# A change to a kernel

A Trainium2 kernel in raw Bass. Each change is traced through the code before it is run; then its result is given, and at the end why.

## The inputs

From the reference program:

~~~python
D_MODEL = 1024
BATCH = 1
SEQ = 256
DEPTH = 1
SSD_INNER = 2 * D_MODEL
SSD_HEAD_DIM = 64
SSD_HEADS = SSD_INNER // SSD_HEAD_DIM
SSD_GROUPS = 8
SSD_HEADS_PER_GROUP = SSD_HEADS // SSD_GROUPS
SSD_STATE = 128
SSD_CONV = 4
SSD_CHUNK = 128
SSD_CONV_DIM = SSD_INNER + 2 * SSD_GROUPS * SSD_STATE
SC_WIDTH = D_MODEL
SC_KERNEL = 3
N_EXPERTS = 64
TOP_K = 8
N_EXPERT_GROUPS = 8
TOPK_EXPERT_GROUPS = 4
D_EXPERT = 256
ROUTED_SCALE = 2.5
MOE_BLOCK = 128
LN_EPS = 1e-5
RMS_EPS = 1e-5
ALPHA = (2.0 * DEPTH) ** 0.25
BETA = (8.0 * DEPTH) ** -0.25
_IN_SIZES = (SSD_INNER, SSD_CONV_DIM, SSD_HEADS, SC_WIDTH, SC_WIDTH, SC_WIDTH, D_MODEL, D_MODEL)
IN_COLS = int(sum(_IN_SIZES))
IN_SPLITS = [int(v) for v in np.cumsum(_IN_SIZES)[:-1]]
DEPTH_2 = 2
HEAD_DIM = 64
FOX_HEADS = 8
FOX_WIDTH = FOX_HEADS * HEAD_DIM
POOL_GROUPS = 4
POOL_WINDOWS = (2, 4, 8, 16)
POOL_WIDTH = D_MODEL - FOX_WIDTH
POOL_GROUP_DIM = POOL_WIDTH // POOL_GROUPS
Q_BLOCK = 128
DECAY_LORA = 64
def setup_inputs(seed=0):
    out = dict(first_inputs(seed))
    for name, value in second_inputs(seed + 1).items():
        if name != "x":
            out[name + "_2"] = value
    return out
def setup_inputs(seed=0):
    import zlib
    import numpy as np
    out = dict(_drawn_inputs(seed))
    spreads = {}
    factors = {'ssd_conv_b': 8.0,
     'ssd_D': 7.569,
     'ssd_norm_w': 2.861,
     'hy_q_gain_2': 4.024,
     'hy_k_gain_2': 4.089,
     'rw_k_k_2': 6.462,
     'rw_ln_b_2': 6.932}
    for name, (base, spread) in spreads.items():
        noise = np.random.default_rng([zlib.crc32(name.encode()), seed]).standard_normal(out[name].shape)
        drawn = base * np.exp(spread * noise) if base else spread * noise
        out[name] = __import__('jax').numpy.asarray(drawn.astype(out[name].dtype))
    for name, factor in factors.items():
        out[name] = (out[name] * factor).astype(out[name].dtype)
    return out
~~~

## The kernel

This version passes the check below. Parts that the changes do not touch are left out, as marked.

~~~python
from contextlib import ExitStack
import concourse.bass as bass
from concourse import mybir
F32 = mybir.dt.float32
F32R = mybir.dt.float32r
I32 = mybir.dt.int32
ALU = mybir.AluOpType
ACT = mybir.ActivationFunctionType
AX_X = mybir.AxisListType.X
P = 128
T = 256
NT = T // P
# ... lines 13 to 18 left out
HD = 64
# ... lines 20 to 36 left out
SLOTS = 6
TW = 2048
# ... lines 39 to 176 left out
def build(nc, a, out, dbg=None):
    with ExitStack() as ctx:
        ring_at = (nc.sbuf_base + 31) // 32 * 32
        ring = ctx.enter_context(nc.sbuf_tensor("ring", [P, SLOTS, TW], F32))
        ring_lo = nc.alloc_sbuf_tensor_at("ring_lo", [P, SLOTS, TW], F32R, offset=ring_at)
        arena_at = (nc.sbuf_base + 31) // 32 * 32
        arena = ctx.enter_context(nc.sbuf_tensor("arena", [P, 16 * TW], F32))
# ... lines 184 to 193 left out
        small = ctx.enter_context(nc.sbuf_tensor("small", [P, 520], F32))
        ps = ctx.enter_context(nc.psum_tensor("ps", [P, BANKS, 512], F32))
        sems = {}
        def sem(name):
            if name not in sems:
                sems[name] = ctx.enter_context(nc.semaphore(name))
            return sems[name]
        def buf(i, n=1):
            return arena[:, i * TW:(i + n) * TW]
# ... lines 203 to 206 left out
        def feat(ap):
            return ap.rearrange("p (c t) -> p c t", t=T)
# ... lines 209 to 218 left out
        def sml(name, n, off=0):
            at = small_at[name] + off
            return small[:, at:at + n]
        gates = sml("G", 2 * (EXPERTS + 1))
        ident, le, gt, ones = const("ident"), const("le"), const("gt"), const("ones")
# ... lines 224 to 232 left out
        def pb(stage, i):
            return ps[:, bank(stage, i), :]
        def claim(pe, stage, i):
            if use(stage, i):
                pe.wait_ge(sem(f"ps_read{bank(stage, i)}"), use(stage, i))
        def filled(mm, stage, i):
            mm.then_inc(sem(f"ps_full{bank(stage, i)}"), 1)
        def full(eng, stage, i):
            eng.wait_ge(sem(f"ps_full{bank(stage, i)}"), use(stage, i) + 1)
        def read(ins, stage, i):
            ins.then_inc(sem(f"ps_read{bank(stage, i)}"), 1)
        def was_read(eng, stage, i):
            eng.wait_ge(sem(f"ps_read{bank(stage, i)}"), use(stage, i) + 1)
        def modulated(eng, stage, half):
            was_read(eng, stage, 4 * half + 3)
# ... lines 248 to 252 left out
        def slot(stage, i):
            return (TILES[stage] + i) % SLOTS
        def loaded(pe, stage, i, rounds=0):
            pe.wait_ge(sem(f"w_loaded{slot(stage, i)}"), ((TILES[stage] + i) // SLOTS + 1 + rounds) * 16)
        def used(mm, stage, i):
            mm.then_inc(sem(f"w_used{slot(stage, i)}"), 1)
        def splits(stage, i, rounds=0):
            s, n = slot(stage, i), i // SLOTS + 1
            for name, width in TILE_STAGES:
                if name == stage:
                    break
                if name in SPLIT:
                    n += sum((TILES[name] + m) % SLOTS == s for m in range(width))
            return n + rounds
        class Steps:
            def __init__(self, eng, order):
                self.eng, self.order, self.counts = eng, order, {}
            def __call__(self, ins, name=None):
                name = name or self.order
                self.counts[name] = self.counts.get(name, 0) + 1
                ins.then_inc(sem(name), 1)
                self.eng.wait_ge(sem(name), self.counts[name])
            def read(self, ins, stage, i):
                ins.then_inc(sem(f"ps_read{bank(stage, i)}"), 1)
                self.eng.wait_ge(sem(f"ps_read{bank(stage, i)}"), use(stage, i) + 1)
        for s in range(SLOTS):
            sem(f"w_loaded{s}")
            sem(f"w_used{s}")
            sem(f"w_hi{s}")
            sem(f"w_split{s}")
        block = ctx.enter_context(nc.Block())
        x = tok(buf(2))
        h_tok = tok(buf(3))
        hT = feat(buf(4))
        mod_gate = buf(1)[:, 0:D]
        c_cols = buf(1)[:, D:D + 256].rearrange("p (k m) -> p k m", m=32)
# ... lines 289 to 294 stand in the diff
        scv = feat(buf(11))
        ga, gb = feat(buf(12)), feat(buf(13))
        b14, b15 = buf(14), buf(15)
        ssdp = b15[:, 0:456]
        rows1 = b15[:, 456:616]
        router_w = b15[:, 616:1128].rearrange("p (k e) -> p k e", e=EXPERTS)
        xs_tok = buf(3, 2).rearrange("p (t n) -> p t n", t=NT)
        y_q = buf(3, 2).rearrange("p (q n) -> p q n", n=HPG * HD)
        b_tok = buf(0)[:, 0:D].rearrange("p (g n) -> p g n", n=STATE)
# ... lines 304 to 318 left out
        rt_scores, biased, picked, gsel, part_no, unit = (pairs_of(b14[:, 128 * i:128 * (i + 1)]) for i in range(6))
# ... lines 320 to 349 left out
        def ring_set(s):
            return ring[:, ring_sets[s]:ring_sets[s] + 2, :].rearrange("p s n -> p (s n)")
        gu_w = [ring_set(0), buf(9, 2), buf(7, 2), ring_set(3), buf(5, 2), spare.rearrange("p s n -> p (s n)")]
        dn_w = [ring[:, 5, :], buf(11), buf(12), ring[:, 2, :], buf(13), twin[:, 0:TW]]
# ... lines 354 to 368 left out
        hT_hi, hT_lo = feat(rbuf(4)), feat(rbuf(13))
        y_hi, y_lo = feat(rbuf(9, 2)), feat(rbuf(7, 2))
        scv_hi, scv_lo = feat(rbuf(5)), feat(rbuf(11))
        h1_lo = feat(rbuf(3))
        w_hi = [rbuf(i) for i in (9, 10, 11, 12, 7, 8)]
        high3 = [high[:, 0, :], high[:, 1, :], twin_r[:, :]]
        def hi_of(stage, i):
            return w_hi[slot(stage, i)] if stage in ("ffn0", "ffn1") else high3[(TILES[stage] + i) % 3]
# ... lines 377 to 384 left out
        pooledT, catT = feat(buf(12)[:, 0:D]), feat(buf(13))
# ... lines 386 to 388 left out
        variant = [feat(buf(6)), feat(buf(7))]
        variant_hi, variant_lo = [feat(rbuf(11)), feat(rbuf(12))], [feat(rbuf(6)), feat(rbuf(7))]
        shifted = feat(buf(5))
# ... lines 392 to 401 left out
        bTf, kTf = feat(buf(11)), feat(buf(12))
# ... lines 403 to 420 left out
        def _(sp):
            def tile(n):
                if n >= SLOTS:
                    sp.wait_ge(sem(f"w_used{n % SLOTS}"), n // SLOTS)
                sp.dma_start(ring[:, n % SLOTS, :], a["weights"][n]).then_inc(sem(f"w_loaded{n % SLOTS}"), 16)
# ... lines 426 to 442 left out
            if dbg:
                for i, (name, ap) in enumerate(dbg):
                    src = {"arena": arena[:], "small": small[:]}[name]
                    sp.dma_start(ap, src).then_inc(sem("dbg"), 16)
                    sp.wait_ge(sem("dbg"), 16 * (i + 1))
        @block.gpsimd
        def _(pool):
            def row(dst, src):
# ... lines 451 to 458 stand in the diff
            row(rows1, a["rows1"]).then_inc(sem("params1_in"), 16)
            pool.dma_start(sml("p2", 84), a["p2_params"]).then_inc(sem("params1_in"), 16)
            pool.dma_start(route, a["route"]).then_inc(sem("params1_in"), 16)
            def rest_of_tiles(stage, n, first=0):
                for i in range(first, n):
                    s = slot(stage, i)
                    pool.wait_ge(sem(f"w_hi{s}"), splits(stage, i))
                    pool.tensor_tensor(ring_lo[:, s, :], ring[:, s, :], hi_of(stage, i).bitcast(F32),
                                       ALU.subtract).then_inc(sem(f"w_split{s}"), 1)
# ... lines 468 to 595 left out
        def _(pe):
            late = []
            def carry(mm):
                if late:
                    mm.then_inc(sem(late.pop(0)), 1)
                return mm
            def used_late(stage, i):
                late.append(f"w_used{slot(stage, i)}")
            def split(stage, i, rounds=0):
                pe.wait_ge(sem(f"w_split{slot(stage, i)}"), splits(stage, i, rounds))
            def three(dst, lhs, stage, tile, cols, start, stop):
                hi, lo = lhs
                w, rest = hi_of(stage, tile)[:, cols], ring_lo[:, slot(stage, tile), cols]
# ... lines 609 to 623 stand in the diff
                                             tile + half, slice((k % 4) * 512, (k % 4 + 1) * 512),
                                             k == 0, k == KC - 1)
                            if k == 4 * half and t == 0:
                                carry(head)
                        if half:
                            filled(mm, stage, unit + t)
                    if not half:
                        used(mm, stage, tile)
                used_late(stage, tile + 1)
            def feat_sum(stage, unit, tile, parts, cols, ready=None):
                claim(pe, stage, unit)
                dst = pb(stage, unit)[:, 0:T]
                hi, lo = parts
                count = hi.shape[1]
                for k in range(count):
                    if ready:
                        ready(k)
                    w, rest = hi_of(stage, tile)[:, cols(k)], ring_lo[:, slot(stage, tile), cols(k)]
                    head = pe.matmul(dst, w, hi[:, k, :], start=(k == 0), stop=False)
                    pe.matmul(dst, w, lo[:, k, :], start=False, stop=False)
                    mm = pe.matmul(dst, rest, hi[:, k, :], start=False, stop=(k == count - 1))
                    if k == 0:
                        carry(head)
                filled(mm, stage, unit)
            def product_feat(stage, parts, unit, tile):
                split(stage, tile)
                for c in range(2):
                    feat_sum(stage, unit + c, tile, parts, lambda k: slice(k * 256 + c * P, k * 256 + (c + 1) * P))
                used_late(stage, tile)
            def small_product(stage, unit, dst, pairs):
                claim(pe, stage, unit)
                for n, (lhs, rhs) in enumerate(pairs):
                    mm = pe.matmul(dst, lhs, rhs, start=(n == 0), stop=(n == len(pairs) - 1))
                    if n == 0 and len(pairs) > 1:
                        carry(mm)
                filled(mm, stage, unit)
            def stack(stage, w, m, parts, turned=None):
                claim(pe, stage, 0)
                groups = P // m
                for n in range(2 * KC):
# ... lines 664 to 666 left out
                    mm = pe.matmul(pb(stage, 0)[g * m:(g + 1) * m, 0:T], w[:, k, :], parts[n % 2][:, k, :].bitcast(F32),
                                   start=(n < groups), stop=(n >= 2 * KC - groups), skip_group_check=True)
                    if n == 0:
                        carry(mm)
                filled(mm, stage, 0)
# ... lines 672 to 675 left out
            def turn(stage, unit, blocks):
                claim(pe, stage, unit)
                for n, src in enumerate(blocks):
                    mm = pe.transpose(pb(stage, unit)[0:src.shape[1], n * P:n * P + src.shape[0]], src, ident)
                    if n == 0 and len(blocks) > 1:
                        carry(mm)
                filled(mm, stage, unit)
            def turn_all(stage, src, chunks):
                for i in range(chunks // 2):
                    turn(stage, i, [src[:, t, (2 * i + c) * P:(2 * i + c + 1) * P] for c in range(2) for t in range(NT)])
            def turn_tile(stage, t):
                for i in range(4):
                    if t == 0:
                        claim(pe, stage, i)
# ... lines 690 to 747 left out
                def step(e, j, rounds=0, first=False, second=False):
                    warm = not first or before > 0
                    gate_up(e, j, rounds, 0, warm, turned=first and TURNED[stage])
                    if not first:
                        turn_hidden(e - 1, 1, warm)
                        down(e - 1, down_tile(j - 1), rounds, 0, second, False)
                    gate_up(e, j, rounds, 1, warm)
                    turn_hidden(e, 0, warm)
                    if not first:
                        down(e - 1, down_tile(j - 1), rounds, 1, second, False)
# ... lines 758 to 782 left out
            def count_tokens():
# ... lines 784 to 791 left out
                for t in range(NT):
                    mm = pe.matmul(count_col, picked[:, t, :], ones[:, 0:1], start=(t == 0), stop=(t == NT - 1),
                                   skip_group_check=True)
                mm.then_inc(sem("slots"), 1)
            def rank_experts(k):
                if k == 2:
                    pe.wait_ge(sem("marks"), 2)
                    pe.matmul(rank_sums, ones[0:EXPERTS, :], ranked, start=True, stop=True,
                              skip_group_check=True).then_inc(sem("slots"), 1)
                if k == 4:
                    pe.wait_ge(sem("marks"), 3)
                    pe.matmul(upto_col, le[0:EXPERTS, 0:EXPERTS], extra, start=True, stop=True,
                              skip_group_check=True).then_inc(sem("slots"), 1)
                if k == 7:
# ... lines 806 to 808 left out
                    pe.matmul(owner_sums, ones[0:EXPERTS, :], owned, start=True, stop=True,
                              skip_group_check=True).then_inc(sem("slots"), 1)
            def routed():
# ... lines 812 to 843 left out
                def down(i):
# ... lines 845 to 847 left out
                    for n in range(2):
# ... lines 849 to 856 left out
                        filled(mm, "moe", mu("y", i, n))
                def combine(i):
# ... lines 859 to 861 left out
                    for t in range(NT):
                        for n in range(2):
                            for part in (y_high, y_low):
                                mm = pe.matmul(ps[:, 2 * t + n, :], places_of[:, i % 2, tokens(t)],
                                               part[:, i % 2, n * 512:(n + 1) * 512], start=False,
                                               stop=(i == STEPS - 1), skip_group_check=True)
                    mm.then_inc(sem("combined"), 1)
                def slot_table(dst, mark):
                    for q in range(16):
                        mm = pe.matmul(dst, token_mark[:, q, :], mark[:, q, :], start=(q == 0), stop=(q == 15),
                                       skip_group_check=True)
                        if q == 0:
                            carry(mm)
# ... lines 875 to 893 left out
            def partial(stage, u):
                claim(pe, stage, 2 * u)
                dst = pb(stage, 2 * u)
                for k in range(KC):
                    if k % 4 == 0:
                        loaded(pe, stage, 2 * u + k // 4)
                    group = slice(32 * (k % 4), 32 * (k % 4) + 32)
                    mm = pe.matmul(dst[group, :], c_cols[:, k, :],
                                   ring[:, slot(stage, 2 * u + k // 4), (k % 4) * 512:(k % 4 + 1) * 512],
                                   start=(k < 4), stop=(k >= 4), skip_group_check=True)
                    if k == 0:
                        carry(mm)
                    if k == 3:
                        used(mm, stage, 2 * u)
                        for half in range(2):
                            r = ADA_ROWS[stage] + 2 * u + half
                            pe.matmul(dst[32 * half:32 * half + 32, 256 * half:256 * half + 256],
                                      ident[0:24, r:r + 1].to_broadcast([24, 32]), ada_bias, start=False, stop=False,
                                      skip_group_check=True)
                filled(mm, stage, 2 * u)
                used_late(stage, 2 * u + 1)
            def spread_sum(stage, u):
                was_read(pe, stage, 2 * u)
                small_product(stage, 2 * u + 1, pb(stage, 2 * u + 1), [(ones, ada_parts[:, u % 2, :])])
            def modulation(stage):
                partial(stage, 0)
                for u in range(1, 4):
                    partial(stage, u)
                    spread_sum(stage, u - 1)
# ... lines 923 to 941 stand in the diff
                product_feat("xbc", (hT_hi, h1_lo), 2 * n, n)
                if n == 0:
                    stack_sums("dt", const("sum4", HEADS), HEADS)
            for n in range(12):
                product_feat("sc", (hT_hi, h1_lo), 2 * n, n)
            pe.wait_ge(sem("dA_ready"), 1)
            dA = sml("dA", 64).rearrange("p (t h) -> p t h", t=NT)
            small_product("dec", 0, pb("dec", 0)[:, 0:HEADS], [(gt, dA[:, 0, :])])
            small_product("dec", 1, pb("dec", 1)[:, 0:HEADS], [(le, dA[:, 1, :])])
            for n in range(8):
                product_feat("gates", (hT_hi, h1_lo), 2 * n, n)
# ... lines 953 to 963 left out
            for q in range(16):
# ... lines 965 to 969 left out
                claim(pe, "ssd", 4 * q + 2)
                for h in range(HPG):
                    pe.matmul(pb("ssd", 4 * q + 2)[:, h * HD:(h + 1) * HD], ssd_s[:, q % 2, h, :],
                              ssd_xdt[:, q % 2, h * HD:(h + 1) * HD], start=(h == 0), stop=False, skip_group_check=True)
                pe.wait_ge(sem("ssd_skip"), q + 1)
                filled(pe.matmul(pb("ssd", 4 * q + 2)[:, 0:256], ident, y_part[:, q % 2, :], start=False, stop=True,
                                 skip_group_check=True), "ssd", 4 * q + 2)
# ... lines 977 to 986 left out
            partial("gate1a", 0)
            spread_sum("gate1a", 0)
            pe.wait_ge(sem("scv_lo"), 1)
            for n in range(4):
                product_feat("sc_out", (scv_hi, scv_lo), 2 * n, n)
                if n == 2:
                    partial("gate1b", 0)
            spread_sum("gate1b", 0)
# ... lines 995 to 998 left out
            for j in range(8):
                split("ssd_out", j)
                feat_sum("ssd_out", j, j, (y_hi, y_lo), lambda k: slice(k * P, (k + 1) * P),
                         ready=None if j else lambda k: was_read(pe, "yT", k // 2))
                used_late("ssd_out", j)
            pe.wait_ge(sem("lo_w_o"), 8)
            for u in range(2):
                product_tok("w_o", (hT_hi, hT_lo), 2 * u, 2 * u)
            modulation("ada2")
# ... lines 1008 to 1027 left out
            for u in range(5):
# ... lines 1029 to 1031 left out
                if u == 3:
                    pe.wait_ge(sem("qk_ready"), 1)
                    for i in range(4):
                        src = (q_tok, k_tok)[i // 2]
# ... lines 1036 to 1100 left out
            for u in range(2):
                product_tok("rw_r", (variant_hi[0], variant_lo[0]), 2 * u, 2 * u,
                            quarter_ready=lambda q: pe.wait_ge(sem("variant_lo"), q + 1))
            for n, stage in ((1, "rw_k"), (2, "rw_v")):
                for u in range(2):
                    product_tok(stage, (variant_hi[n % 2], variant_lo[n % 2]), 2 * u, 2 * u,
                                ready=lambda half: pe.wait_ge(sem("variant_lo"), 2 * n + half + 3))
# ... lines 1108 to 1151 left out
            def unit(kind, q, i=0):
# ... lines 1153 to 1241 left out
            def chain(c):
                t, at = c // 2, by64(c % 2)
                dst = unit("s", c)
                for h in range(RW_H):
                    p, j, cols = h // 2, h % 2, slice(h * HD, (h + 1) * HD)
                    out = dst[by64(j), p * HD:(p + 1) * HD]
                    pe.matmul(out, b_hat[at, t, cols], u_rw[at, t, cols], start=(p == 0), stop=False,
                              skip_group_check=True)
                    mm = pe.matmul(out, k_hat[at, t, cols], v_rw[at, t, cols], start=False, stop=(c == 0),
                                   skip_group_check=True)
# ... lines 1252 to 1322 left out
        def _(act):
# ... lines 1324 to 1331 left out
            def scaled_feat(stage, dst, gain, first, end):
                for i in range(first, end):
                    full(act, stage, i)
                    for c in range(2):
                        ins = fn(dst[:, 2 * i + c, :], pb(stage, i)[:, c * T:(c + 1) * T], ACT.Copy,
                                 scale=gain[:, 2 * i + c:2 * i + c + 1])
                        step(ins) if c == 0 else step.read(ins, stage, i)
            def round_tile(stage, i, rounds=0, turn=False):
                loaded(act, stage, i, rounds)
                s = slot(stage, i)
                if turn or (stage not in ("ffn0", "ffn1", "moe") and i >= 3):
                    act.wait_ge(sem(f"w_used{slot(stage, i - 3)}"), (TILES[stage] + i - 3) // SLOTS + 1)
                fn(hi_of(stage, i), ring[:, s, :], ACT.Copy).then_inc(sem(f"w_hi{s}"), 1)
# ... lines 1345 to 1351 left out
            def hT_parts(stage, gain=None):
                for i in range(4):
                    full(act, stage, i)
                    if gain is None:
                        fn(rbuf(4)[:, i * 512:(i + 1) * 512], pb(stage, i), ACT.Copy).then_inc(sem("hT_hi"), 1)
                    else:
                        for c in range(2):
                            fn(hT_hi[:, 2 * i + c, :], pb(stage, i)[:, c * T:(c + 1) * T], ACT.Copy,
                               scale=gain[:, 2 * i + c:2 * i + c + 1]).then_inc(sem("hT_hi"), 1)
# ... lines 1361 to 1368 left out
            def centred_rows(t):
                scales[0] += 1
                act.wait_ge(sem("scale_ready"), scales[0])
                fn(x[:, t, :], x[:, t, :], ACT.Identity, bias=sml("ms", 1, t),
                   scale=sml("rs", 1, t)).then_inc(sem("scaled"), 1)
            def scaled_rows(shifted=False):
                scales[0] += 1
                act.wait_ge(sem("scale_ready"), scales[0])
                if shifted:
                    ins = fn(h_tok[:, 0, :], x[:, 0, :], ACT.Identity, bias=sml("ms", 1), scale=sml("rs", 1))
                else:
                    ins = fn(h_tok[:, 0, :], x[:, 0, :], ACT.Copy, scale=sml("rs", 1))
                ins.then_inc(sem("scaled"), 1)
# ... lines 1382 to 1388 left out
            def experts(stage):
# ... lines 1390 to 1393 left out
                def hidden(e, t, warm=True):
# ... lines 1395 to 1397 left out
                    fn(hidT_hi[:, t, :], ps[:, 6 + t, 0:T], ACT.Copy).then_inc(sem(f"hidT_hi{t}"), 1)
                def one(e, j, rounds=0, first=False, second=False, last=False):
                    if not last:
                        round_tile(stage, gate_up_tile(j + 1, 0), rounds)
                        round_tile(stage, gate_up_tile(j + 1, 1), rounds)
                    elif stage in NEXT:
                        round_tile(NEXT[stage], 0)
                        round_tile(NEXT[stage], 1)
# ... lines 1406 to 1408 left out
                    round_tile(stage, down_tile(j, last), rounds)
# ... lines 1410 to 1425 left out
            def routed():
                def x_half(i):
# ... lines 1428 to 1430 left out
                    read(fn(x_cols[:, 0:4, :], pb("moe", mu("x", i, 0)).rearrange("p (k n) -> p k n", n=P),
                            ACT.Copy), "moe", mu("x", i, 0))
                def y_rounded(i):
                    if i >= 2:
                        act.wait_ge(sem("combined"), i - 1)
                    for n in range(2):
                        full(act, "moe", mu("y", i, n))
                        fn(y_high[:, i % 2, n * 512:(n + 1) * 512], pb("moe", mu("y", i, n)),
                           ACT.Copy).then_inc(sem("y_high"), 1)
                x_half(0)
                for i in range(STEPS):
# ... lines 1442 to 1452 left out
                    read(fn(hid_cols[:, i % 2, :, :], pb("moe", mu("hid", i))[:, 0:256].rearrange(
                        "p (f n) -> p f n", f=2), ACT.Copy), "moe", mu("hid", i))
                round_tile("hy_in", 0)
                y_rounded(STEPS - 1)
                round_tile("hy_in", 1)
            def partial_sums(stage, *us):
                for u in us:
                    full(act, stage, 2 * u)
                    if u >= 2:
                        full(act, stage, 2 * u - 3)
                    step.read(fn(ada_parts[:, u % 2, :], pb(stage, 2 * u), ACT.Copy, scale=1.0 / 32), stage, 2 * u)
# ... lines 1464 to 1472 stand in the diff
            def round_until(tile):
                while rounded[0] <= min(tile + 3, TILES["sc_out"] + 1 - TILES["z"]):
                    round_tile("z", rounded[0])
                    rounded[0] += 1
            def projection_tile(stage, unit):
                return TILES[stage] - TILES["z"] + unit // 2
            for i in range(8):
                round_until(i // 2 * 2 + 1)
# ... lines 1481 to 1493 left out
            for j in range(8):
# ... lines 1495 to 1498 left out
                step.read(fn(conv_acc[:, j % 2, :], pb("sc", 3 * j)[:, 0:T], ACT.Copy), "sc", 3 * j)
# ... lines 1500 to 1508 left out
            for i in range(0, 8, 2):
                full(act, "xsT", i)
                step.read(fn(xs_tok[:, i // 4, i % 4 * 512:(i % 4 + 1) * 512], pb("xsT", i), ACT.Copy), "xsT", i)
# ... lines 1512 to 1517 left out
            def skip(q):
# ... lines 1519 to 1521 left out
                for h in range(HPG):
                    ins = fn(y_part[:, q % 2, h * HD:(h + 1) * HD],
                             xs_tok[:, t, g * 256 + h * HD:g * 256 + (h + 1) * HD], ACT.Copy,
                             scale=row1("D", HEADS)[:, g * HPG + h:g * HPG + h + 1])
                ins.then_inc(sem("ssd_skip"), 1)
# ... lines 1527 to 1530 left out
            for q in range(16):
# ... lines 1532 to 1535 left out
                if 1 <= q <= 8:
                    full(act, "ssd", 4 * q - 1)
                    step.read(fn(ssd_state[:, q - 1, :], pb("ssd", 4 * q - 1)[:, 0:256], ACT.Copy), "ssd", 4 * q - 1)
                if q == 11:
                    round_tile("sc_out", 2, turn=True)
                if q == 13:
                    was_read(act, "ssd", 4 * (GROUPS - 1) + 2)
                    fn(rbuf(5), buf(11), ACT.Copy).then_inc(sem("scv_hi"), 1)
# ... lines 1544 to 1561 left out
            for j in range(8):
                act.wait_ge(sem("merged"), j + 1)
                fn(hT_hi[:, j, :], ga[:, j, :], ACT.Copy).then_inc(sem("hi_w_o"), 1)
# ... lines 1565 to 1581 left out
            act.dma_start(h2_rows.rearrange("(t p) n -> p t n", p=P), h_tok).then_inc(sem("h2_stored"), 16)
# ... lines 1583 to 1607 left out
            for i in range(10):
# ... lines 1609 to 1618 left out
                if i == 8:
                    act.wait_ge(sem(f"w_used{slot('hy_in', 7)}"), (TILES["hy_in"] + 7) // SLOTS + 1)
                    round_tile("hy_out", 0)
                    act.wait_ge(sem(f"w_used{slot('hy_in', 8)}"), (TILES["hy_in"] + 8) // SLOTS + 1)
# ... lines 1623 to 1652 left out
            fn(rbuf(4)[:, 0:D], buf(13)[:, 0:D], ACT.Copy).then_inc(sem("hi_catT"), 1)
            for i in range(2):
                full(act, "attT", i)
                fn(rbuf(4)[:, D + i * 512:D + (i + 1) * 512], pb("attT", i), ACT.Copy).then_inc(sem("hi_catT"), 1)
# ... lines 1657 to 1667 left out
            def round_quarter(q):
                act.wait_ge(sem("variant"), q + 1)
                at = slice(q * 512, (q + 1) * 512)
                fn(rbuf(11)[:, at], buf(6)[:, at], ACT.Copy).then_inc(sem("variant_hi"), 1)
# ... lines 1672 to 1676 left out
            def round_variant(n):
                for half in range(2):
                    act.wait_ge(sem("variant"), 2 * n + half + 3)
                    at = slice(half * D, (half + 1) * D)
                    fn(rbuf(11 + n % 2)[:, at], buf(6 + n % 2)[:, at], ACT.Copy).then_inc(sem("variant_hi"), 1)
# ... lines 1682 to 1733 left out
            def level(q, lv):
# ... lines 1735 to 1737 left out
                if lv == 0:
                    read(fn(mq[q][:, :, 1, :], heads(pb("rk", rk("x0", q))), ACT.Copy), "rk", rk("x0", q))
# ... lines 1740 to 1758 left out
            round_tile("rw_o", 0)
# ... lines 1760 to 1768 left out
            round_tile("rw_o", 2)
            root(16, 16)
            hT_parts("yoT")
            act.wait_ge(sem("rw_y"), 2)
            round_tile("rw_o", 1)
# ... lines 1774 to 1778 left out
            hT_parts("f1T", p2("ffn_norm", 8, 8))
            experts("ffn1")
        @block.vector
        def _(dve):
            step = Steps(dve, "dve_order")
            ts, tt, stt = dve.tensor_scalar, dve.tensor_tensor, dve.scalar_tensor_tensor
            M, A, S = ALU.mult, ALU.add, ALU.subtract
            roots = [0]
            def inverse_root(n, off=0):
                roots[0] += 1
                dve.wait_ge(sem("root_done"), roots[0])
                step(dve.reciprocal(sml("rs", n, off), sml("rs", n, off)))
            def sums_done(stage, t):
                dve.wait_ge(sem(f"down_done{t}"), EXPERTS_BEFORE[stage] + EXPERTS_OF[stage])
            def half_moments(src, t, half):
                step(dve.bn_stats(sml("st", 6, 12 * t + 6 * half), src[:, t, half * 512:(half + 1) * 512]))
                if half:
                    step(dve.bn_aggr(sml("mv", 2, 2 * t), sml("st", 12, 12 * t)))
            def moments(src):
                for t in range(NT):
# ... lines 1799 to 1811 stand in the diff
                step(stt(out=sml("ms", 1, t), in0=mv[:, t, 0:1], scalar=mv[:, t, 0:1], in1=mv[:, t, 1:2], op0=M, op1=A))
                step(ts(sml("sq", 1, t), sml("ms", 1, t), RMS_EPS_2, None, A), "root_asked")
            def centre(t):
                inverse_root(1, t)
                step(stt(out=sml("ms", 1, t), in0=mv[:, t, 0:1], scalar=-1.0, in1=sml("rs", 1, t), op0=M, op1=M),
                     "scale_ready")
            def rms_of_first():
                roots[0] += 1
                dve.wait_ge(sem("root_done"), roots[0])
                step(dve.reciprocal(sml("rs", 1), sml("rs", 1)), "scale_ready")
            def rms_of_second(name):
                ask_rms(1)
                inverse_root(1, 1)
                step(ts(h_tok[:, 1, :], x[:, 1, :], sml("rs", 1, 1), None, M), name)
            scaled_seen = [0]
            def norm_with_gain(gain, bias, name, ask, answer):
                for t in range(NT):
                    scaled_seen[0] += 1
                    dve.wait_ge(sem("scaled"), scaled_seen[0])
                    step(tt(x[:, t, :], x[:, t, :], gain, M))
# ... lines 1832 to 1841 left out
            def modulation(stage):
                for u in range(4):
                    part = h_tok[:, :, u // 2 * 512:(u // 2 + 1) * 512]
                    full(dve, stage, 2 * u + 1)
                    mod = rows(pb(stage, 2 * u + 1), NT)
                    if u % 2 == 0:
                        step.read(stt(out=part, in0=mod, scalar=1.0, in1=part, op0=A, op1=M), stage, 2 * u + 1)
                    else:
                        step.read(tt(part, mod, part, A), stage, 2 * u + 1)
# ... lines 1851 to 1854 left out
            def rest_of_tile(stage, i, rounds=0):
                s = slot(stage, i)
                dve.wait_ge(sem(f"w_hi{s}"), splits(stage, i, rounds))
                tt(ring_lo[:, s, :], ring[:, s, :], hi_of(stage, i).bitcast(F32), S).then_inc(sem(f"w_split{s}"), 1)
            def rest_ahead(stage, u, n):
                for i in ((0, 1, 2) if u < 0 else (2 * u + 3, 2 * u + 4)):
                    if i < n:
                        rest_of_tile(stage, i)
            def rest_of_tiles(stage, *tiles):
                for i in tiles:
                    rest_of_tile(stage, i)
            hT_hi_seen = [0]
            def hT_parts(stage, gain=None, lo=13):
                for i in range(4):
                    chunks = 1 if gain is None else 2
                    hT_hi_seen[0] += chunks
                    dve.wait_ge(sem("hT_hi"), hT_hi_seen[0])
                    for c in range(chunks):
                        if gain is None:
                            at = slice(i * 512, (i + 1) * 512)
                            step.read(tt(rbuf(lo)[:, at], pb(stage, i), rbuf(4)[:, at].bitcast(F32), S), stage, i)
                        else:
                            j = 2 * i + c
                            ins = stt(out=hT_lo[:, j, :], in0=pb(stage, i)[:, c * T:(c + 1) * T],
                                      scalar=gain[:, j:j + 1], in1=hT_hi[:, j, :].bitcast(F32), op0=M, op1=S)
                            step(ins) if c == 0 else step.read(ins, stage, i)
# ... lines 1881 to 1889 left out
            def placed(between):
# ... lines 1891 to 1921 left out
                step(tt(moved, upto_col, extra, S))
                step(ts(moved, moved, float(GROUP), float(P * FIRST_STEP["over"]), M, A))
                step(tt(moved, moved, cap, S))
                step(tt(moved, moved, base, S))
                for v, col in enumerate((base, cap, moved)):
# ... lines 1927 to 1933 left out
                step(tt(unit, place, base_row, A))
                step(tt(part_no, part_no, moved_row, M))
                step(tt(unit, unit, part_no, A))
                step(tt(unit, unit, picked, M))
                for t in range(NT):
                    step(dve.max(key[:, t, :], unit[:, t, :]))
                between()
            def experts(stage):
# ... lines 1942 to 1946 left out
                def hidden(e, t):
                    dve.wait_ge(sem(f"hidT_hi{t}"), before + e + 1)
                    tt(hidT_lo[:, t, :], ps[:, 6 + t, 0:T], hidT_hi[:, t, :].bitcast(F32), S).then_inc(sem(f"hidT{t}"), 1)
                def one(e, j, rounds=0, first=False, last=False):
                    if not last:
                        rest_of_tile(stage, gate_up_tile(j + 1, 0), rounds)
                        rest_of_tile(stage, gate_up_tile(j + 1, 1), rounds)
                    elif stage in NEXT:
                        rest_of_tile(NEXT[stage], 0)
                        rest_of_tile(NEXT[stage], 1)
# ... lines 1957 to 1959 left out
                    rest_of_tile(stage, down_tile(j, last), rounds)
# ... lines 1961 to 1970 left out
                with dve.Fori(1, count // 2) as i:
                    for j in range(2):
                        one(i * 2 + j, j + 2, rounds=i - 1)
                for e in range(count // 2 * 2, count):
                    one(e, e, last=(e == count - 1))
                hidden(count - 1, 1)
            step(dve.memset(sml("one", 1), 1.0))
            step(dve.memset(sml("eps", 1), RMS_EPS_2))
# ... lines 1979 to 1989 stand in the diff
            dt, dA, dec = sml("dt", 64), sml("dA", 64), sml("dec", 64)
            dve.wait_ge(sem("params1_in"), 80)
            for t in range(NT):
                full(dve, "dt", 1 + t)
                step.read(tt(dt[:, t * HEADS:(t + 1) * HEADS], pb("dt", 1 + t)[:, 0:HEADS], row1("dt_bias", HEADS), A),
                          "dt", 1 + t)
            step(stt(out=dA, in0=dt, scalar=-1.0, in1=dt, op0=M, op1=ALU.max), "dt_abs")
            dve.wait_ge(sem("params1_in"), 80)
            conv_w = sp_param("conv_w", 128).rearrange("p (j k) -> p j k", k=4)
            sc_w = sp_param("sc_w", 24).rearrange("p (j k) -> p j k", k=3)
            def convolve(acc, src, w, first_tap):
                step(ts(acc, src, w[:, first_tap:first_tap + 1], None, M))
                for i in range(1, first_tap):
                    step(stt(out=acc[:, i:T], in0=src[:, 0:T - i], scalar=w[:, first_tap - i:first_tap - i + 1],
                             in1=acc[:, i:T], op0=M, op1=A))
                return stt(out=acc[:, first_tap:T], in0=src[:, 0:T - first_tap], scalar=w[:, 0:1],
                           in1=acc[:, first_tap:T], op0=M, op1=A)
            for j in range(32):
# ... lines 2008 to 2011 left out
                step.read(dve.tensor_copy(sml("ms", 1), pb("xbc", j)[:, 0:1]), "xbc", j)
# ... lines 2013 to 2071 left out
            for i in range(8):
                dve.wait_ge(sem("y_hi"), 2 * i + 2)
                for c in range(2):
                    j = 2 * i + c
                    ins = stt(out=y_lo[:, j, :], in0=pb("yT", i)[:, c * T:(c + 1) * T],
# ... lines 2077 to 2265 left out
            def row_max(h):
# ... lines 2267 to 2269 left out
                src = pb("att", 3 * h)[:, 0:3 * P].rearrange("p (b n) -> p b n", n=P)
                step(dve.tensor_copy(att_l[:, h % 2, 1, 0:P], src[:, 1, :]))
                step.read(tt(att_l[:, h % 2, :, P:2 * P], src[:, 0:3:2, :], rows(const("neg"), NT), A), "att", 3 * h)
                step(dve.tensor_reduce(sml("ms", 2), att_l[:, h % 2, :, :], AX_X, ALU.max))
                step(ts(sml("rs", 2, 2 * h), sml("ms", 2), -1.0, None, M), "att_max")
            def attend(h):
# ... lines 2276 to 2278 left out
                for t in range(NT):
                    ins = stt(out=att_tok[:, t, cols], in0=pb("att", 3 * h + 2)[:, t * HD:(t + 1) * HD],
# ... lines 2281 to 2667 left out
~~~

## The check

Each version is built for the chip and then run in the instruction-level simulator with its race detector on. The run must end, and the outputs must be finite and agree with the reference within bounds. A version can fail by a data race, a semaphore race, a deadlock, NaN or inf, wrong values, a read of memory that it has not written, or a refusal by the build. The simulator fills memory that was never written with NaN and refuses most reads of bytes that still belong to an earlier tile.

## Change 1, to the kernel above

~~~diff
--- before.py
+++ after.py
@@ -289,6 +289,8 @@
         ada_parts = buf(14)[:, 512:1536].rearrange("p (s n) -> p s n", s=2)
         stacked = buf(1)[:, D + 512:D + 512 + T]
         ada_bias = buf(1)[0:24, D + 768:2 * D]
+        h1_cols = sml("dt", 16)
+        h1_whole = feat(buf(12))
         zs = buf(5, 2).rearrange("p (t n) -> p t n", t=NT)
         xsF = feat(buf(7, 2))
         bF, cF = feat(buf(9)), feat(buf(10))
@@ -451,8 +453,8 @@
                 return pool.dma_start(dst, src.to_broadcast([P, src.shape[1]]))
             pool.dma_start(sml("c", 8), a["c"]).then_inc(sem("c_in"), 16)
             pool_step = Steps(pool, "pool_order")
+            pool.dma_start(ada_bias, a["b_ada"]).then_inc(sem("b_ada_in"), 16)
             pool.dma_start(x, a["x"][0].rearrange("(t p) n -> p t n", p=P)).then_inc(sem("x_in"), 16)
-            pool.dma_start(ada_bias, a["b_ada"]).then_inc(sem("b_ada_in"), 16)
             modulated(pool, "ada1", 1)
             pool.dma_start(ssdp, a["ssd_params"]).then_inc(sem("params1_in"), 16)
             pool.dma_start(b15[:, 616:1128], a["router_w"]).then_inc(sem("params1_in"), 16)
@@ -609,15 +611,18 @@
                 head = pe.matmul(dst, hi, w, start=start, stop=False, skip_group_check=True)
                 pe.matmul(dst, hi, rest, start=False, stop=False, skip_group_check=True)
                 return head, pe.matmul(dst, lo, w, start=False, stop=stop, skip_group_check=True)
-            def product_tok(stage, lhs, unit, tile, ready=None, quarter_ready=None):
+            def product_tok(stage, lhs, unit, tile, ready=None, quarter_ready=None, by_quarter=None):
                 for t in range(NT):
                     claim(pe, stage, unit + t)
                 for half in range(2):
                     if ready:
                         ready(half)
-                    split(stage, tile + half)
+                    if half or not by_quarter:
+                        split(stage, tile + half)
                     for t in range(NT):
                         for k in range(4 * half, 4 * half + 4):
+                            if by_quarter and t == half == 0:
+                                by_quarter(k)
                             if quarter_ready and t == k % 2 == 0:
                                 quarter_ready(k // 2)
                             head, mm = three(pb(stage, unit + t), [part[:, k, tokens(t)] for part in lhs], stage,
@@ -923,19 +928,39 @@
             pe.wait_ge(sem("c_cols"), 1)
             pe.wait_ge(sem("const_in"), 16)
             pe.wait_ge(sem("b_ada_in"), 16)
-            modulation("ada1")
-            modulated(pe, "ada1", 0)
+            def column_sums(u):
+                was_read(pe, "ada1", 2 * u)
+                claim(pe, "ada1", 2 * u + 1)
+                for j in range(4):
+                    mm = pe.matmul(pb("ada1", 2 * u + 1)[:, j:j + 1], ada_parts[:, u % 2, j * P:(j + 1) * P],
+                                   ones[:, 0:1], start=True, stop=True, skip_group_check=True)
+                    if j == 0:
+                        carry(mm)
+                filled(mm, "ada1", 2 * u + 1)
+            partial("ada1", 0)
+            partial("ada1", 1)
+            column_sums(0)
+            column_sums(1)
+            pe.wait_ge(sem("x_normed"), 2)
             turn_half("h1T", 0)
-            spread_sum("ada1", 3)
-            modulated(pe, "ada1", 1)
             turn_half("h1T", 1)
+            for u in (2, 3):
+                partial("ada1", u)
+                column_sums(u)
             def four_chunks(stage):
                 def ready(half):
                     was_read(pe, stage, 2 * half)
                     was_read(pe, stage, 2 * half + 1)
                 return ready
+            def half_of_h1(half):
+                pe.wait_ge(sem("h1_lo"), 4 * half + 4)
+            def quarter_of_z(k):
+                if k < 3:
+                    pe.wait_ge(sem("z0_split"), k + 1)
+                else:
+                    split("z", 0)
             for u in range(4):
-                product_tok("z", (hT_hi, h1_lo), 2 * u, 2 * u, ready=four_chunks("h1T"))
+                product_tok("z", (hT_hi, h1_lo), 2 * u, 2 * u, ready=half_of_h1, by_quarter=None if u else quarter_of_z)
             pe.wait_ge(sem("params1_in"), 80)
             stack("dt", sp_param("dt_w", 256).rearrange("p (k m) -> p k m", m=HEADS), HEADS, (hT_hi, h1_lo))
             for n in range(16):
@@ -1464,9 +1489,19 @@
             act.wait_ge(sem("c_in"), 16)
             step(fn(sml("sq", 8), sml("c", 8), ACT.Silu), "c_silu")
             root(2)
-            partial_sums("ada1", 0, 1, 2, 3)
-            round_tile("z", 0)
-            hT_parts("h1T")
+            def h1_rounded(half):
+                for c in range(4 * half, 4 * half + 4):
+                    act.wait_ge(sem("h1_whole"), c + 1)
+                    fn(hT_hi[:, c, :], h1_whole[:, c, :], ACT.Copy).then_inc(sem("hT_hi"), 1)
+            partial_sums("ada1", 0, 1)
+            h1_rounded(0)
+            partial_sums("ada1", 2, 3)
+            loaded(act, "z", 0)
+            s = slot("z", 0)
+            for k in range(4):
+                cols = slice(512 * k, 512 * k + 512)
+                fn(hi_of("z", 0)[:, cols], ring[:, s, cols], ACT.Copy).then_inc(sem("z0_hi" if k < 3 else f"w_hi{s}"), 1)
+            h1_rounded(1)
             round_tiles("z", 1, 2)
             all_read(act, "ada1", 8)
             rounded = [3]
@@ -1799,13 +1834,13 @@
                     for half in range(2):
                         half_moments(src, t, half)
             mv = sml("mv", 4).rearrange("p (t m) -> p t m", m=2)
-            def layer_norm(dst, src, known=False):
+            def layer_norm(dst, src, known=False, name=None):
                 if not known:
                     moments(src)
                 step(ts(sml("sq", 2), mv[:, :, 1], EPS, None, A), "root_asked")
                 inverse_root(2)
                 for t in range(NT):
-                    step(ts(dst[:, t, :], src[:, t, :], mv[:, t, 0:1], sml("rs", 1, t), S, M))
+                    step(ts(dst[:, t, :], src[:, t, :], mv[:, t, 0:1], sml("rs", 1, t), S, M), name)
             def ask_deviation(t):
                 step(ts(sml("sq", 1, t), mv[:, t, 1:2], EPS, None, A), "root_asked")
             def ask_rms(t):
@@ -1979,11 +2014,44 @@
             dve.wait_ge(sem("c_silu"), 1)
             step(dve.tensor_copy(c_cols, spread(sml("sq", 8), 32)), "c_cols")
             dve.wait_ge(sem("x_in"), 16)
-            layer_norm(h_tok, x)
-            modulation("ada1")
-            rest_of_tile("z", 0)
-            full(dve, "h1T", 3)
-            hT_parts("h1T", lo=3)
+            layer_norm(h_tok, x, name="x_normed")
+            def h1_columns(half):
+                for n, gain in enumerate((1.0, 0.0)):
+                    i = 4 * half + 2 * n + 1
+                    full(dve, "ada1", i)
+                    step.read(ts(h1_cols[:, 8 * n + 4 * half:8 * n + 4 * half + 4], pb("ada1", i)[:, 0:4], gain, None, A),
+                              "ada1", i)
+            def h1_sums(half):
+                for c in range(4 * half, 4 * half + 4):
+                    if c % 2 == 0:
+                        full(dve, "h1T", c // 2)
+                    ts(h1_whole[:, c, :], pb("h1T", c // 2)[:, c % 2 * T:(c % 2 + 1) * T], h1_cols[:, c:c + 1],
+                       h1_cols[:, 8 + c:9 + c], M, A).then_inc(sem("h1_whole"), 1)
+                for i in range(2 * half, 2 * half + 2):
+                    dve.wait_ge(sem("h1_whole"), 2 * i + 2)
+                    read(dve.tensor_copy(sml("ms", 1), pb("h1T", i)[:, 0:1]), "h1T", i)
+            def h1_rest(half):
+                for c in range(4 * half, 4 * half + 4):
+                    hT_hi_seen[0] += 1
+                    dve.wait_ge(sem("hT_hi"), hT_hi_seen[0])
+                    tt(h1_lo[:, c, :], h1_whole[:, c, :], hT_hi[:, c, :].bitcast(F32), S).then_inc(sem("h1_lo"), 1)
+            def z0_rest(k):
+                s, cols = slot("z", 0), slice(512 * k, 512 * k + 512)
+                if k < 3:
+                    dve.wait_ge(sem("z0_hi"), k + 1)
+                else:
+                    dve.wait_ge(sem(f"w_hi{s}"), splits("z", 0))
+                tt(ring_lo[:, s, cols], ring[:, s, cols], hi_of("z", 0)[:, cols].bitcast(F32),
+                   S).then_inc(sem("z0_split" if k < 3 else f"w_split{s}"), 1)
+            h1_columns(0)
+            h1_sums(0)
+            h1_rest(0)
+            h1_columns(1)
+            z0_rest(0)
+            h1_sums(1)
+            for k in range(1, 4):
+                z0_rest(k)
+            h1_rest(1)
             rest_of_tiles("z", 1, 2)
             for u in range(3):
                 rest_ahead("z", u, 8)
~~~

### Trace

1. The hunks, in order.
 - Views: `h1_cols = sml("dt", 16)` in `small`; `h1_whole = feat(buf(12))` in the arena.
 - Pool: the `ada_bias` DMA now precedes the `x` DMA. Semaphores `b_ada_in` and `x_in` are unchanged.
 - `product_tok`: gains `by_quarter`, which replaces the `split` of half 0.
 - PE: `modulation("ada1")` and `modulated` waits go. `column_sums` arrives (ada1 units 1, 3, 5, 7), both `turn_half` calls move before partials 2 and 3, and z waits on `h1_lo` and `z0_split`.
 - ACT: `h1_rounded` (`h1_whole` -> `hT_hi`), and z tile 0 rounded in four quarters (`z0_hi`, `w_hi`).
 - `layer_norm`: gains `name`.
 - DVE: `modulation`, `full(dve, "h1T", 3)` and `hT_parts("h1T", lo=3)` go. `h1_columns`, `h1_sums`, `h1_rest` and `z0_rest` arrive.

2. Views. `h1_cols` lies in `dt`, whose printed main write comes after z, once `full(dve, "dt", 1 + t)` is met. `h1_whole` lies in buffer 12, shared with `ga` (the gates stage) and with later uses. z weights use `high3`, because `hi_of` sends only ffn0 and ffn1 to `w_hi`, so rounding z does not touch buffer 12. No early conflict shows.

3. The DMA order. Both have their own semaphores, and PE waits `b_ada_in` 16 while DVE waits `x_in` 16. The swap is closed by those waits.

4. Is `column_sums` arithmetically right? `ada_parts[:, u % 2, j*P:(j+1)*P]` is the stationary operand, [128,128], and `ones[:, 0:1]` the moving one. The output is [128,1]: the sum over partitions for feature j*128+p. The copies in the four groups of 32 were scaled by 1/32 in `partial_sums`, so the sum is the modulation value. Four `start=True` matmuls go to one bank, in disjoint columns. Each is a whole group, so the cleared bits of the PSUM page (the Trainium skill, "PSUM") do no harm: data stays.
 `h1_columns(0)` reads units 1 and 3, adding 1.0 to the first and 0.0 to the second. This matches the old scale (u even) and shift (u odd). `h1_columns(1)` reads units 5 and 7 into columns 4..7 and 12..15. Values close.

5. Can `ada_parts` be overwritten early? For u=2 ACT waits `full(act, stage, 1)`, which is `column_sums(0)` finished. For u=3 it waits unit 3. Closed by `full(act, stage, 2 * u - 3)`.

6. Deadlock? PE: partials 0 and 1, column sums 0 and 1 (needing ACT's reads of units 0 and 2), `x_normed` 2, turns, partials 2 and 3. ACT runs `partial_sums("ada1", 0, 1)`, then waits `h1_whole` 1..4, which DVE gives after `full` of h1T units 0 and 1. PE's partial 2 needs no later ACT action; its column sum needs ACT's read of unit 4, which follows `h1_rounded(0)`. Late `w_used` marks are carried: tile 3 by `column_sums(0)`, tile 5 by `column_sums(2)`, tile 7 by `column_sums(3)`. The bank map is left out, so the claims of h1T ahead of ada1 units 4..7 cannot be counted exactly. The printed waits show no cycle.

7. z tile 0. ACT increments `z0_hi` to 3, then `w_hi0`-style once; DVE increments `z0_split` to 3, then `w_split` once. PE calls `quarter_of_z(k)` at k=0, 1, 2 waiting 1, 2, 3, and at k=3 `split`. Chunk k of half 0 uses columns `(k % 4) * 512`, so the quarters match. For t=1 every quarter is already awaited. Half 1 does `split(stage, 1)`. Closed.
 `hT_hi` is raised 4 + 4 times and `hT_hi_seen` is advanced 4 + 4, so the later offset agrees.

8. Now the removed `full(dve, "h1T", 3)`. Which bytes does `h1_lo` own? `h1_lo = feat(rbuf(3))`, `h_tok = tok(buf(3))`: one buffer, 2048 columns. `feat` is `p (c t)` with t=256, so chunk c is columns 256c..256c+255. `tok` is left out, but it is indexed `[:, t, n]` with n up to 1024; taken as t outermost, like `xs_tok`, token tile 0 is columns 0..1023.
 `h1_rest(0)` therefore writes chunks 0..3, columns 0..1023: all of `h_tok[:, 0, :]`.

9. Who still reads those bytes? The old PE waited `modulated(pe, "ada1", 0)` before `turn_half("h1T", 0)`; modulation half 0 covers `h_tok[:, :, 0:512]`, and half 1 covers 512:1024. So `turn_half(.., 1)` transposes `h_tok[:, t, 512:1024]` for both t, into h1T units 2 and 3. The body of `turn_half` is left out; this reading rests on those waits and on the pattern in `turn_all`, two 128-column blocks per unit. For t=0 it reads buffer columns 512..1023, which are exactly chunks 2 and 3 of `h1_lo`.

10. Is the write of chunk 2 ordered after those transposes? DVE's waits before it:
 - `full(dve, "ada1", 1)` and `3`: PE column sums, earlier than any turn.
 - `full(dve, "h1T", c // 2)` for c=0 and 2: units 0 and 1 only.
 - `h1_whole` 2 and 4: DVE's own.
 - `hT_hi` 1, 2, 3 for chunk 2, and 4 for chunk 3.
 ACT raised those `hT_hi` after `h1_whole` and after reads of ada1 units 0 and 2. It passes no wait on h1T units 2 or 3 before them; `partial_sums("ada1", 2, 3)` comes after `h1_rounded(0)`.
 PE issues `turn_half(.., 1)` after `turn_half(.., 0)`, so completion of unit 1 says nothing about unit 2 being done. The first DVE wait on units 2 and 3 is in `h1_sums(1)`, after `h1_rest(0)`. Thus the DVE write of `h1_lo[:, 2:4]` and the PE read of `h_tok[:, 0, 512:1024]` are unordered. The engines run independently and synchronise only through semaphores (the Trainium skill, "Trainium Architecture"). In practice PE is likely to finish first, so values may come out right; the ordering is still missing.

11. Could `h1_rest(1)` have the same fault? It follows `h1_sums(1)`, which waits units 2 and 3; all turns are then done. Closed.

12. A lesser place: `h1_sums` issues two `tensor_copy` into `sml("ms", 1)` with no wait on the first. Both are DVE writes to the same cell and nothing reads it between. Whether that pair counts as a race the Trainium skill does not say; it would be the same kind of failure.

13. Weighing: the arithmetic, counts and waits of the new paths close. The unclosed item is the WAR overlap of `h1_lo` chunks 2 and 3 with the second-half transposes, present on every schedule as a missing order. The forecast is a report by the race detector on buffer 3, between DVE's `h1_rest(0)` and PE's `turn_half("h1T", 1)`.

Verdict before the run: it fails with a data race (chance of passing: 8 in 100).

### Result

The version failed with a data race.

~~~text
RaceCondition: Single-core race (core 0)
WRITE(small) without proper synchronization with prior op WRITE(small) which is DVE instruction #20, but this WRITE is only synchronized with DVE instructions through #19.
Prior Instruction I-13975 : DVE TensorCopy wait:S[h1_whole]>=2 out=[dt.float32@small_set+36:[[520, 128], [1, 1]]] in=[dt.float32@ps_set:[[4096, 128], [1, 1]]]  update:S[ps_read0]++1
Current Instruction I-13977 : DVE TensorCopy wait:S[h1_whole]>=4 out=[dt.float32@small_set+36:[[520, 128], [1, 1]]] in=[dt.float32@ps_set+512:[[4096, 128], [1, 1]]]  update:S[ps_read1]++1
~~~

## Trying a fix

Step 12 found this fault: I-13977 repeats the write of I-13975, DVE #20, into `small` column 36, while `h1_whole` 4 covers only through #19. `step.read` supplies the missing wait. Step 10's unordered `h1_lo` write gets `full(dve, "h1T", 3)`.

~~~diff
--- before.py
+++ after.py
@@ -2030,5 +2030,5 @@
                 for i in range(2 * half, 2 * half + 2):
                     dve.wait_ge(sem("h1_whole"), 2 * i + 2)
-                    read(dve.tensor_copy(sml("ms", 1), pb("h1T", i)[:, 0:1]), "h1T", i)
+                    step.read(dve.tensor_copy(sml("ms", 1), pb("h1T", i)[:, 0:1]), "h1T", i)
             def h1_rest(half):
                 for c in range(4 * half, 4 * half + 4):
@@ -2046,4 +2046,5 @@
             h1_columns(0)
             h1_sums(0)
+            full(dve, "h1T", 3)
             h1_rest(0)
             h1_columns(1)
~~~

`step.read` keeps the same single increment of `ps_read` and adds DVE's wait for it, so each copy follows the previous one. The new `full` puts both half turns before `h1_rest(0)`; PE reaches them without later DVE work, since banks 2 and 3 are likely released by `partial_sums` and `h1_columns(0)`. The new risk is a left-out wait in `turn_half` that closes a cycle, or a further race that this one hid. Chance of passing: 77 in 100.

The patched version passed the check.

The pass confirms that the copies into `sml("ms", 1)` are now ordered and that no cycle arises; the patched version was not run on a chip. The patch cures the reported fault. The `full` hunk was not tested alone, and its need and its bank reasoning rest partly on left-out lines. It gives up the overlap of `h1_rest(0)` with the second half turn.

## Why change 1 failed

The rule comes from the message: a DVE write must be synchronised with an earlier DVE write to the same cell, and issue order does not count. Before the change `hT_parts` made no scratch copy and signalled through `step.read`, which also waits.

On a chip this pair does no harm by the printed code: both values are throwaways, and the printed uses of `ms` write it before reading.

The trace in hindsight. The verdict was right, but by a wrong cause. Step 13 expected a report "on buffer 3, between DVE's `h1_rest(0)` and PE's `turn_half`"; the message names `small`, DVE against DVE. Step 13's statements that the "waits of the new paths close" and that the overlap is "The unclosed item" are false too: step 12 had left the two `tensor_copy` writes open, and they come earlier in DVE's order. Step 12 found the real pair and set it aside as "A lesser place"; the result settles its doubt.

The overlap of steps 8 to 10 was not reported in the failing run; its layout rests partly on the left-out `tok` and `turn_half`. The patched version does not have it: `full(dve, "h1T", 3)` now precedes `h1_rest(0)`. Step 6's bank claims also rested on left-out lines.

To carry over. When a change adds dummy copies on one engine only to signal that a PSUM bank was read, check that a wait which covers the first copy's completion precedes the next write to the same scratch cell.
